# A change to a kernel

A Trainium2 kernel in Tile. Each change is traced through the code before it is run; then its result is given, and at the end why.

## The inputs

From the reference program:

~~~python
D_MODEL = 2048
BATCH = 1
SEQ = 256
DEPTH = 1
MLA_HEADS = 8
MLA_Q_RANK = 512
MLA_KV_RANK = 256
MLA_NOPE_DIM = 128
MLA_ROPE_DIM = 64
MLA_QK_DIM = MLA_NOPE_DIM + MLA_ROPE_DIM
MLA_V_DIM = 128
MLA_WIDTH = MLA_HEADS * MLA_V_DIM
ROPE_THETA = 10000.0
Q_BLOCK = 128
NEG_INF = -1e30
GLA_HEADS = 4
GLA_VALUE_DIM = D_MODEL // 2
GLA_KEY_DIM = GLA_VALUE_DIM // 2
GLA_HEAD_K = GLA_KEY_DIM // GLA_HEADS
GLA_HEAD_V = GLA_VALUE_DIM // GLA_HEADS
GLA_GATE_RANK = 16
GLA_GATE_TAU = 16.0
GLA_CHUNK = 64
MIX_WIDTH = MLA_WIDTH + GLA_VALUE_DIM
IN_SPLITS = (MLA_Q_RANK, MLA_KV_RANK, MLA_ROPE_DIM,
             GLA_KEY_DIM, GLA_KEY_DIM, GLA_VALUE_DIM, GLA_GATE_RANK, GLA_VALUE_DIM)
IN_COLS = sum(IN_SPLITS)
D_FF = -(-8 * D_MODEL // (3 * 256)) * 256
N_MOD = 6
RMS_EPS = 1e-6
N_META = 16
HEAD_DIM = 128
FOX_HEADS = 6
FOX_W = FOX_HEADS * HEAD_DIM
DIFF_HEADS = 4
DIFF_QK = 64
DIFF_V = 128
DIFF_W = DIFF_HEADS * DIFF_V
CONV_CH = 768
CONV_WIDTH = 31
D_FF_2 = 5632
O_FQ = 0
def setup_inputs(seed=0):
    out = dict(first_inputs(seed))
    for name, value in second_inputs(seed + 1).items():
        if name != "x":
            out[name + "_2"] = value
    return out
def setup_inputs(seed=0):
    import zlib
    import numpy as np
    out = dict(_drawn_inputs(seed))
    spreads = {}
    factors = {'g_pre_mix': 2.675,
     'g_post_mix': 3.994,
     'g_q': 8.0,
     'g_kv': 5.933,
     'g_gla': 13.775,
     'g_pre_ffn': 4.081,
     'g_post_ffn': 16.978,
     'b_f_2': 48.255,
     'lam_q1_2': 200.0,
     'lam_k1_2': 4.9,
     'lam_q2_2': 33.472,
     'lam_k2_2': 20.035,
     'g_sub_2': 53.874,
     'b_dw_2': 22.354,
     'ln_b_2': 119.866,
     'ln_g_2': 44.708,
     'g_pre_mix_2': 3.128,
     'g_post_mix_2': 12.417,
     'g_pre_ffn_2': 3.314,
     'g_post_ffn_2': 14.428}
    for name, (base, spread) in spreads.items():
        noise = np.random.default_rng([zlib.crc32(name.encode()), seed]).standard_normal(out[name].shape)
        drawn = base * np.exp(spread * noise) if base else spread * noise
        out[name] = __import__('jax').numpy.asarray(drawn.astype(out[name].dtype))
    for name, factor in factors.items():
        out[name] = (out[name] * factor).astype(out[name].dtype)
    return out
~~~

## The kernel

This version passes the check below. Parts that the changes do not touch are left out, as marked.

~~~python
import math
from collections import deque
from contextlib import ExitStack, contextmanager
import numpy as np
import concourse.bacc as bacc
import concourse.bass as bass
import concourse.tile as tile
from concourse import mybir
from concourse.bass_utils import run_bass_kernel_spmd
F32 = mybir.dt.float32
F32R = mybir.dt.float32r
BF16 = mybir.dt.bfloat16
# ... lines 13 to 18 left out
T = 256
D = 2048
KT = 16
NM = 16
L = T + NM
HQ = L - 14
FF = 44
# ... lines 26 to 41 left out
for _name, _w in (
# ... lines 43 to 45 left out
    ("g_sub_2", 1), ("w_dw_2", 186), ("b_dw_2", 6), ("ln_g_2", 6), ("ln_b_2", 6), ("w_ffn_conv_2", 132),
    ("inv_freq", 1), ("c", 16), ("rope_sign", 1),
):
    COLS[_name] = (_n, _w)
# ... lines 50 to 60 stand in the diff
        for s in reversed(range(len(stages))):
# ... lines 62 to 67 stand in the diff
        self.q = deque()
    def add(self, gen):
        self.q.append(gen)
    def pump(self, n=1):
        while n and self.q:
            try:
                next(self.q[0])
                n -= 1
            except StopIteration:
                self.q.popleft()
    def drain(self):
# ... lines 79 to 85 stand in the diff
        self.ctx = ctx
        self.cp = pool("const", 1)
        self.bp = pool("big", 1)
        self.wp = pool("wsplit", self.PIECES)
# ... lines 90 to 92 left out
        self.raw_pools = {"raw": (pool("raw", self.RAW), self.RAW)}
        self.n = 0
        self.items, self.next_dma, self.next_item = [], 0, 0
        self.used, self.raws, self.cur = {}, {}, None
# ... lines 97 to 104 stand in the diff
        self.n += 1
        return f"{s}_{self.n}"
    @contextmanager
    def phase(self, h2=0, h1=0, f=False, raw=0, own=None):
        old = {k: getattr(self, k, None) for k in ("p2", "p1", "fp", "pc")}
# ... lines 110 to 125 left out
        if raw:
            del self.raw_pools[own or "rawx"]
# ... lines 128 to 135 stand in the diff
    def h1(self, shape, dt=F32, s="h1"):
        return self.p1.tile(shape, dt, tag="h1", name=self.nm(s))
    def sm(self, shape, dt=F32, s="sm"):
        return self.sp.tile(shape, dt, tag="sm", name=self.nm(s))
    def const(self, shape, dt=F32, s="c", pool=None):
        return (pool or self.cp).tile(shape, dt, name=self.nm(s), tag=self.nm(s))
    def own(self, shape, dt=F32, s="own"):
        return self.const(shape, dt, s, self.pc)
    def ps(self, s="ps"):
        return self.pp.tile([128, 512], F32, tag="ps", name=self.nm(s))
    def col(self, name, i=0, n=1):
        o, w = COLS[name]
        return self.cols[:, o + i:o + i + n]
    def add_w(self, ap, pieces, pool="raw"):
        self.items.append(("w", ap, pieces, pool))
# ... lines 151 to 154 left out
    def issue_dma(self):
        while self.next_dma < min(len(self.items), self.dma_limit):
            j = self.next_dma
            _, ap, _, key = self.items[j]
            if key not in self.raw_pools:
                return
            pool, bufs = self.raw_pools[key]
# ... lines 162 to 166 left out
            raw = pool.tile([128, 2048], F32, tag="raw", name=self.nm("raw"))
            self.nc.sync.dma_start(raw[:, :n], ap)
            self.raws[j] = raw
    def split_next(self):
        nc = self.nc
        while self.cur is None:
# ... lines 173 to 180 stand in the diff
            if kind == "ada":
                self.gemv(raw, *info)
# ... lines 183 to 189 stand in the diff
        n = left.pop(0)
        hi = self.wp.tile([128, 1024], F32R, tag="whi", name=self.nm("whi"))
        lo = self.wp.tile([128, 1024], F32R, tag="wlo", name=self.nm("wlo"))
        nc.scalar.copy(hi[:, :n], raw[:, o:o + n])
        nc.vector.tensor_tensor(out=lo[:, :n], in0=raw[:, o:o + n], in1=hi[:, :n].bitcast(F32), op=ALU.subtract)
        self.cur[2] = o + n
        if not left:
            self.cur = None
# ... lines 198 to 245 stand in the diff
            self.pending_ada = None
    def gemv_first(self):
        while self.items[self.next_item][0] == "ada":
            _, _, info, key = self.items[self.next_item]
            self.gemv(self.raws.pop(self.next_item), *info)
# ... lines 251 to 272 left out
        self.nc.vector.tensor_tensor(out=a, in0=a, in1=self.col("b_ada", c, n), op=ALU.add)
    def mm3(self, ps, whi, wlo, xhi, xlo, start, stop, share=False):
        mm = self.nc.tensor.matmul
        mm(ps, whi, xhi, start=start, stop=False, skip_group_check=share)
        mm(ps, whi, xlo, start=False, stop=False, skip_group_check=share)
        mm(ps, wlo, xhi, start=False, stop=stop, skip_group_check=share)
    def split_hi_lo(self, dst, src, W, eng=None):
        self.nc.scalar.copy(dst[:, 0, :W], src)
        self.nc.vector.tensor_tensor(out=dst[:, 1, :W], in0=src, in1=dst[:, 0, :W].bitcast(F32), op=ALU.subtract)
    def rstd_from(self, ps, W, n, eps, out=None):
        nc = self.nc
        r = self.h1([128, W], s="rstd") if out is None else out
        nc.scalar.activation(r, ps, AF.Sqrt, scale=1.0 / n, bias=self.eps[eps])
        nc.vector.reciprocal(r, r)
        return r
    def plan(self):
        I = self.I
# ... lines 290 to 314 left out
        lo = len(self.items)
        for it in rest:
# ... lines 317 to 325 left out
        late = len(self.items) - 14
        self.spread(late, len(self.items) - 1, both[36:])
        self.spread(lo, late, both[:36])
# ... lines 329 to 338 stand in the diff
    def put_g2(self, it):
        c, i, j = it
        self.add_w(self.I["w_g2"][j], (1024, 1024))
# ... lines 342 to 346 left out
        for i, it in enumerate(self.items[lo:hi]):
# ... lines 348 to 352 left out
    def setup(self):
        nc, I = self.nc, self.I
# ... lines 355 to 359 left out
        self.ones = self.const([128, 128], s="ones")
# ... lines 361 to 368 left out
        self.ada = self.const([128, 96], s="ada")
# ... lines 370 to 375 left out
        nc, I = self.nc, self.I
# ... lines 377 to 380 left out
        self.ident, self.tri, self.swap, self.dup, self.swapdup = (
            k("ident"), k("tri"), k("swap"), k("dup"), k("swapdup"))
# ... lines 383 to 387 left out
        self.identb = self.const([128, 128], BF16, s="identb")
        self.maskb = self.const([128, 128], BF16, s="maskb")
# ... lines 390 to 438 left out
        x, W = self.x, T
        sides = Sides()
        with self.phase(own="mix1"):
# ... lines 442 to 458 left out
                st = self.ps("st")
# ... lines 460 to 502 left out
        hi, lo, n = self.take()
# ... lines 504 to 511 left out
        _, c, p = it
# ... lines 513 to 549 left out
    def make_h(self, xk, rstd, gcol, W, shift=None, heap=False):
# ... lines 551 to 561 left out
    def ntile(self, ps, hs, W):
        k = 0
        nk = len(hs)
        while k < nk:
            hi, lo, n = self.take()
            for j in range(n // 128):
                c = slice(j * 128, j * 128 + 128)
                self.mm3(ps, hi[:, c], lo[:, c], hs[k][:, 0, :W], hs[k][:, 1, :W], start=(k == 0), stop=(k == nk - 1))
# ... lines 570 to 590 stand in the diff
        W = T
        tiles = []
        for i in range(3):
            t = self.h2([128, 512], s="cqraw")
            (nc.vector.tensor_copy if i % 2 else nc.scalar.copy)(t, self.g1[i])
            tiles.append(t)
        raw = [tiles[i // 2][:, (i % 2) * 256:(i % 2) * 256 + 256] for i in range(6)]
        self.cq, self.ckv = [], []
        res = []
        for lo, hi, nfeat in ((0, 4, 512), (4, 6, 256)):
            st = self.ps("cst")
            for i in range(lo, hi):
                sq = self.h1([128, W], s="sq")
# ... lines 604 to 607 left out
        for lo, hi, nfeat, st in res:
# ... lines 609 to 673 left out
                def fin(t=t, t1=t1):
                    p = self.ps("sw")
                    nc.tensor.matmul(p[:, :T], self.swap, t, start=True, stop=True)
                    nc.vector.tensor_tensor(out=t, in0=p[:, :T], in1=self.sin, op=ALU.mult)
                    nc.vector.tensor_tensor(out=t1, in0=t1, in1=t, op=ALU.add)
                    self.qr[j] = t1
# ... lines 680 to 700 left out
        ts = []
# ... lines 702 to 721 left out
        S = {}
# ... lines 723 to 737 left out
        def st1(h):
            d = S[h]
            eb, enb, ek = d["eb"], d["enb"], d["ek"]
            nc.vector.scalar_tensor_tensor(out=eb, in0=self.qg[h], scalar=dks, in1=eb, op0=ALU.mult, op1=ALU.mult)
            nc.vector.tensor_tensor(out=enb, in0=self.kg[h], in1=enb, op=ALU.mult)
            nc.vector.tensor_tensor(out=ek[:, 0:192], in0=self.kg[h][:, 0:192], in1=ek[:, 0:192], op=ALU.mult)
            d["qd"] = eb
# ... lines 745 to 802 left out
        S = {}
# ... lines 804 to 821 left out
    def mla(self):
        nc = self.nc
        sc = 192 ** -0.5
        mm = nc.tensor.matmul
        S = {}
        def st0(h):
            ps = self.ps("sc")
            r = slice((h % 2) * 64, (h % 2) * 64 + 64)
            qt, kt = self.qn.pop(h), self.kn.pop(h)
            qn, kn, qr, kr = qt[:, h % 2, :T], kt[:, h % 2, :T], self.qr[h // 2], self.krot
            mm(ps[:, 0:128], qn[:, 0:128], kn[:, 0:128], start=True, stop=False)
            mm(ps[:, 0:128], qr[r, 0:128], kr[r, 0:128], start=False, stop=False)
            mm(ps[:, 0:128], self.identb, self.maskb, start=False, stop=True)
            mm(ps[:, 128:384], qn[:, 128:256], kn, start=True, stop=False)
            mm(ps[:, 128:384], qr[r, 128:256], kr[r, :], start=False, stop=False)
            mm(ps[:, 256:384], self.identb, self.maskb, start=False, stop=True)
            S[h] = dict(ps=ps)
        def st1(h):
            ps = S[h].pop("ps")
            S[h]["p"] = self.softmax(ps, ((0, 128), (128, 384)), sc)
        def st2(h):
            p = S[h].pop("p")
            pt = self.ps("pt")
            for i in range(3):
                nc.tensor.transpose(pt[:, i * 128:i * 128 + 128], p[:, i * 128:i * 128 + 128], self.ident)
            t = self.h2([128, 384], s="pT")
            nc.scalar.copy(t, pt[:, 0:384])
            S[h]["pT"] = t
        def st3(h):
            pT = S.pop(h)["pT"]
            ps = self.ps("pv")
            c = slice((h % 4) * 128, (h % 4) * 128 + 128)
            mm(ps[:, 0:256], self.vm[0][h // 4][:, c], pT[:, 0:256], start=True, stop=False)
            mm(ps[:, 128:256], self.vm[1][h // 4][:, c], pT[:, 256:384], start=False, stop=True)
            t = self.hh([128, 2, L], F32R, s="o")
            self.split_hi_lo(t, ps[:, :T], T)
            self.o[h] = t
        stages = [st0, st1, st2, st3]
# ... lines 860 to 866 left out
    def softmax(self, ps, segs, scale):
# ... lines 868 to 880 left out
        for i, (a, b) in enumerate(segs):
# ... lines 882 to 912 stand in the diff
            self.evac_f(ps, n, W, True, True)
    def evac_f(self, ps, n, W, first, last):
# ... lines 915 to 918 left out
        src = ps[:, :W] if first else f
# ... lines 920 to 926 left out
        else:
            sq = self.h1([128, W], s="sq")
            nc.scalar.activation(sq, src, AF.Square)
            nc.vector.tensor_tensor(out=self.ssq, in0=self.ssq, in1=sq, op=ALU.add)
        nc.scalar.activation(f, src, AF.Copy, scale=self.gain(n))
    def post_norm(self, W):
        st = self.ps("st")
# ... lines 934 to 941 left out
    def residual(self, W, off, stats, gain, shift=None):
# ... lines 943 to 946 left out
        st = self.ps("st2")
        sqs = []
# ... lines 949 to 978 left out
        I = self.I
# ... lines 980 to 986 left out
    def ffn_core(self, conv, gain, lead):
# ... lines 988 to 992 left out
        for pi, (j0, nj) in enumerate(PARTS):
# ... lines 994 to 1001 left out
            def evac(j, pg, pu):
# ... lines 1003 to 1023 left out
                    nc.scalar.activation(s, s, AF.Silu, bias=b[:, 0:1])
                    v.scalar_tensor_tensor(out=s, in0=u, scalar=b[:, 1:2], in1=s, op0=ALU.add, op1=ALU.mult)
# ... lines 1026 to 1032 stand in the diff
                    self.f = self.fp.tile([128, KT, HQ], F32, name=self.nm("f"), tag="f")
                    self.gain = gain
# ... lines 1035 to 1041 left out
            for n in range(KT):
                ps = self.ps("d")
                self.ntile(ps[:, :T], hid, T)
                self.evac_f(ps, n, T, pi == 0, pi == len(PARTS) - 1)
# ... lines 1046 to 1069 stand in the diff
            nc.tensor.transpose(rt[0:n, i * 128:i * 128 + 128], self.r[:, a:a + n], self.ident)
        self.rt = self.own([128, 3], s="rt")
# ... lines 1072 to 1078 stand in the diff
                ps = [self.ps("p2") for _ in range(2)]
                self.ntile2(ps, self.h, [L] * 2, [0] * 2, pump)
# ... lines 1081 to 1089 stand in the diff
        v = nc.vector
        lamv = self.h1([128, 256], s="lamv")
        nc.scalar.dma_start(lamv, self.I["lam"].partition_broadcast(128))
# ... lines 1093 to 1104 left out
    def evac2(self, what, ps):
        nc = self.nc
        kind, i = what
# ... lines 1108 to 1127 left out
        elif kind in ("fq", "dq"):
            t = self.h1([128, HQ], s="q")
            v.scalar_tensor_tensor(out=t, in0=ps[:, 14:L], scalar=128 ** -0.5 if kind == "fq" else 1.0,
                                   in1=r[:, 14:L], op0=ALU.mult, op1=ALU.mult)
            self.u[kind, i] = t
        elif kind in ("fk", "dk"):
            t = self.h1([128, L], s="k")
            v.tensor_tensor(out=t, in0=ps[:, :L], in1=r, op=ALU.mult)
            self.u[kind, i] = t
# ... lines 1137 to 1143 stand in the diff
        nc.tensor.transpose(p[:, 0:128], t[:, 16:144], self.ident)
        nc.tensor.transpose(p[:, 128:256], t[:, 144:272], self.ident)
        nc.tensor.transpose(p[0:16, 256:384], t[:, 0:16], self.ident)
        v = self.h2([128, 3, 128], s="vn")
        vf = v.rearrange("p a b -> p (a b)")
        nc.scalar.activation(vf[:, 0:128], p[:, 0:128], AF.Copy, scale=self.rt[:, 0:1])
        nc.scalar.activation(vf[:, 128:256], p[:, 128:256], AF.Copy, scale=self.rt[:, 1:2])
# ... lines 1151 to 1161 stand in the diff
        v = nc.vector
        P = slice(0, 6)
        e = self.h1([128, L], s="fe")
# ... lines 1165 to 1177 left out
        self.cum = self.own([128, L], s="cum")
        self.ncum = self.own([128, L], s="ncum")
# ... lines 1180 to 1214 stand in the diff
            nc.vector.scalar_tensor_tensor(out=ys[i], in0=ys[i], scalar=self.col("ln_g_2", i), in1=rstd,
                                           op0=ALU.mult, op1=ALU.mult)
        for i in range(6):
            nc.scalar.activation(ys[i], ys[i], AF.Silu, bias=self.col("ln_b_2", i))
        yield
        for i in range(6):
            t = self.ytile()
            self.split_hi_lo(t, ys[i], HQ)
# ... lines 1223 to 1255 stand in the diff
        tr = nc.tensor.transpose
        tr(pt[:, 0:128], p[:, 16:144], self.ident)
        tr(pt[:, 128:256], p[:, 160:288], self.ident)
        tr(pt[:, 256:384], p[:, 288:416], self.ident)
        tr(pm[0:16, 0:128], p[:, 0:16], self.ident)
        tr(pm[0:16, 128:256], p[:, 144:160], self.ident)
        t = self.h2([128, 384], s="pT")
        m = self.h1([128, 256], s="pm")
        nc.scalar.copy(t, pt[:, 0:384])
        nc.vector.tensor_copy(m[0:16, :], pm[0:16, 0:256])
        return t, m
    def fox_pv(self, h, v, pT, pm):
        nc = self.nc
        mm = nc.tensor.matmul
        ps = self.ps("fo")
        mm(ps[:, 2:258], v[:, 0], pT[:, 0:256], start=True, stop=False)
        mm(ps[:, 2:258], v[0:16, 2], pm[0:16, :], start=False, stop=False)
        mm(ps[:, 130:258], v[:, 1], pT[:, 256:384], start=False, stop=True)
        t = self.ytile()
        nc.scalar.copy(t[:, 0, 2:HQ], ps[:, 2:HQ])
        nc.vector.tensor_tensor(out=t[:, 1, 2:HQ], in0=ps[:, 2:HQ], in1=t[:, 0, 2:HQ].bitcast(F32),
                                op=ALU.subtract)
        self.y[h] = t
    def small_softmax(self, ps, n, scale):
        nc = self.nc
        v = nc.vector
        s3 = ps[0:2, 0:n * 16].rearrange("p (a b) -> p a b", b=16)
        mx = self.sm([128, 8], s="hmx")
        v.tensor_reduce(out=mx[0:2, 0:n], in_=s3, axis=AX.X, op=ALU.max)
        p = self.h1([128, n, 16], s="hp")
        v.tensor_tensor(out=p[0:2], in0=s3, in1=mx[0:2, 0:n].unsqueeze(2).to_broadcast([2, n, 16]),
                        op=ALU.subtract)
        nc.scalar.activation(p[0:2], p[0:2], AF.Exp, scale=scale)
        l = self.sm([128, 8], s="hl")
        v.tensor_reduce(out=l[0:2, 0:n], in_=p[0:2], axis=AX.X, op=ALU.add)
        v.reciprocal(l[0:2, 0:n], l[0:2, 0:n])
        return p, l
    def fox_halo(self):
        nc = self.nc
        mm = nc.tensor.matmul
        p, l = self.small_softmax(self.fhs, 6, 1.0)
        nc.vector.tensor_tensor(out=p[0:2], in0=p[0:2], in1=l[0:2, 0:6].unsqueeze(2).to_broadcast([2, 6, 16]),
                                op=ALU.mult)
        yield
        pt = self.ps("fht")
        for h in range(6):
            nc.tensor.transpose(pt[0:16, 2 * h:2 * h + 2], p[0:2, h, :], self.ident[0:2, 0:2])
        pT = self.sm([128, 12], s="hpT")
        nc.vector.tensor_copy(pT[0:16, :], pt[0:16, 0:12])
        yield
        po = self.ps("fho")
        for h in range(6):
            mm(po[:, 2 * h:2 * h + 2], self.u["fv", h][0:16, 2], pT[0:16, 2 * h:2 * h + 2], start=True, stop=True)
        for h in range(6):
            t = self.y[h]
            nc.scalar.copy(t[:, 0, 0:2], po[:, 2 * h:2 * h + 2])
            nc.vector.tensor_tensor(out=t[:, 1, 0:2], in0=po[:, 2 * h:2 * h + 2], in1=t[:, 0, 0:2].bitcast(F32),
                                    op=ALU.subtract)
        yield
    def diff(self):
        nc = self.nc
        v = nc.vector
        mm = nc.tensor.matmul
        sc = 64 ** -0.5
        S = {}
        yb = [self.h2([128, 4, 128], s="yd") for _ in range(2)]
        yh = self.h2([128, 4, 128], s="ydh")
        def st0(h):
            q, k = self.u["dq", h], self.u["dk", h]
            pss = []
            for m in range(2):
                r = slice(m * 64, m * 64 + 64)
                ps = self.ps("dsc")
                for b, (a, n) in enumerate(((0, 144), (144, 272))):
                    mm(ps[:, a:a + n], q[r, 2 + 128 * b:130 + 128 * b], k[r, 0:n], start=True, stop=False)
                    mm(ps[:, a + n - 128:a + n], self.identb, self.maskb, start=False, stop=True)
                pss.append(ps)
            S[h] = pss
        def st1(h):
# ... lines 1335 to 1359 left out
        def st2(h):
            S[h] = self.p_transpose(S[h])
        def st3(h):
            pT, pm = S.pop(h)
            vn = self.u["dv", h]
            ps = self.ps("do")
            for b in range(2):
                o = ps[:, b * 128:b * 128 + 128]
                mm(o, pm[0:16, b * 128:b * 128 + 128], vn[0:16, 2], start=True, stop=False)
                mm(o, pT[:, b * 128:b * 128 + 128], vn[:, 0], start=False, stop=(b == 0))
                if b:
# ... lines 1371 to 1377 stand in the diff
            r = slice(m * 64, m * 64 + 64)
            for h in range(4):
                o = ps[0:2, h * 16:h * 16 + 16]
                mm(o, self.u["dq", h][r, 0:2], self.u["dk", h][r, 0:16], start=True, stop=False)
                mm(o, self.identb[0:16, 14:16], self.maskb[0:16, 0:16], start=False, stop=True)
            pm_.append(ps)
        yield
        (p1, l1), (p2, l2) = [self.small_softmax(ps, 4, sc) for ps in pm_]
        v.tensor_scalar(out=l2[0:2, 0:4], in0=l2[0:2, 0:4], scalar1=self.lam[0:2], scalar2=None, op0=ALU.mult)
        for p, l in ((p1, l1), (p2, l2)):
            v.tensor_tensor(out=p[0:2], in0=p[0:2], in1=l[0:2, 0:4].unsqueeze(2).to_broadcast([2, 4, 16]),
                            op=ALU.mult)
        v.tensor_tensor(out=p1[0:2], in0=p1[0:2], in1=p2[0:2], op=ALU.subtract)
        yield
        pt = self.ps("dht")
        for h in range(4):
            nc.tensor.transpose(pt[0:16, 2 * h:2 * h + 2], p1[0:2, h, :], self.ident[0:2, 0:2])
        pT = self.sm([128, 8], s="hpT")
        v.tensor_copy(pT[0:16, :], pt[0:16, 0:8])
        yield
        po = self.ps("dho")
# ... lines 1399 to 1439 left out
    def run(self):
# ... lines 1441 to 1445 left out
        at = lambda t, o=0: (lambda k: t[:, o + k:o + k + 1])
        with self.tc.tile_pool(name="csilu", bufs=1) as cs:
            self.csilu = cs.tile([128, D], F32, name="csilu", tag="csilu")
            self.c32 = cs.tile([128, 16, 32], F32, name="c32", tag="c32")
            self.arows = cs.tile([128, 512], F32, name="arows", tag="arows")
# ... lines 1451 to 1453 left out
            with self.phase(f=True):
# ... lines 1455 to 1458 left out
                with self.phase(h2=16, h1=12):
# ... lines 1460 to 1462 left out
                    self.split_hi_lo(shift, self.ada[:, 48:64], 16)
                    self.ffn_core(False, at(mod2), self.residual(T, NM, (T, NM), at(gf), shift))
                with self.phase(h1=12):
                    self.dump("x1", self.x)
# ... lines 1467 to 1483 stand in the diff
def tiles_of(w, k_order=None):
    K, N = w.shape
    t = w.reshape(K // 128, 128, N // 128, 128).transpose(2, 1, 0, 3)
# ... lines 1487 to 1510 stand in the diff
def layouts(i):
    f = np.float32
    a = {}
    a["x"] = i["x"][0].T.reshape(16, 128, 256).transpose(1, 0, 2)
# ... lines 1515 to 1528 left out
    uq = i["w_uq"][0].reshape(512, 8, 192)
    uqs = []
    for j in range(4):
        rope = np.concatenate([uq[:, 2 * j, 128:], uq[:, 2 * j + 1, 128:]], 1)
# ... lines 1533 to 1539 stand in the diff
    ts = []
    for k, n in TILES2:
        if k == "ff":
            c = w[:, 2304:2310]
            c = np.concatenate([c] * 21 + [c[:, :2]], 1)
# ... lines 1545 to 1554 stand in the diff
        o, n = COLS[name]
        cols[:, o:o + n] = v.reshape(128, n)
    for n in ("b_ada", "g_pre_mix", "g_post_mix", "g_pre_ffn", "g_post_ffn", "g_q", "g_kv", "g_pre_mix_2",
              "g_post_mix_2", "g_pre_ffn_2", "g_post_ffn_2", "g_sub_2", "b_dw_2", "ln_g_2", "ln_b_2"):
# ... lines 1559 to 1580 left out
    I = {}
    for name, v in arrays.items():
        I[name] = nc.dram_tensor(f"in_{name}", list(v.shape), mybir.dt.from_np(v.dtype), kind="ExternalInput").ap()
# ... lines 1584 to 1597 left out
~~~

## The check

Each version is built for the chip and then run in the instruction-level simulator with its race detector on. The run must end, and the outputs must be finite and agree with the reference within bounds. A version can fail by a data race, a semaphore race, a deadlock, NaN or inf, wrong values, a read of memory that it has not written, or a refusal by the build. The simulator fills memory that was never written with NaN and refuses most reads of bytes that still belong to an earlier tile. Tile gives a tile its slot at its first write; tiles of one tag take their slots in the order in which the code first writes them, while other ready work may be reordered; a deadlock over slots is found when the kernel is built.

## Change 1, to the kernel above

~~~diff
--- before.py
+++ after.py
@@ -50,11 +50,14 @@
     _n += _w
 NCOLS = _n
 KC = {n: i * 128 for i, n in enumerate(("ident", "tri", "swap", "dup", "swapdup", "mask"))}
-TILES2 = ([("ff", 0)] + [(k, i) for i in range(6) for k in ("ca", "cg")]
-          + [(k, i) for i in range(4) for k in ("dq", "dk", "dv")]
-          + [(k, i) for i in range(6) for k in ("fq", "fk", "fv")])
-ORDER1 = list(range(8, 16)) + list(range(8))
-ORDER2 = list(range(10, 16)) + list(range(6, 10)) + list(range(6))
+TILES2 = ([("ff", 0)] + [(k, i) for i in range(6) for k in ("ca", "cg")] + [("dv", i) for i in range(4)]
+          + [(k, i) for i in range(4) for k in ("dq", "dk")] + [("fv", i) for i in range(6)]
+          + [(k, i) for i in range(6) for k in ("fq", "fk")])
+FIRST, FIRST2 = 3, 5
+EARLY1 = list(range(8, 16))
+LATE1 = list(range(8))
+EARLY2 = list(range(10, 16)) + list(range(6, 10)) + [0, 1, 2]
+LATE2 = [3, 4, 5]
 def pipe(items, stages, every=1):
     n = len(items)
     for t in range((n - 1) * every + len(stages)):
@@ -62,6 +65,22 @@
             i, rest = divmod(t - s, every)
             if rest == 0 and 0 <= i < n:
                 stages[s](items[i])
+        yield
+def stream(n, ready, stages):
+    m = len(stages)
+    at = []
+    i = 0
+    while i < n or at:
+        for s in reversed(range(m)):
+            for it in [x for x in at if x[1] == s]:
+                stages[s](it[0])
+                it[1] += 1
+        at = [x for x in at if x[1] < m]
+        if i < n and ready(i):
+            stages[0](i)
+            if m > 1:
+                at.append([i, 1])
+            i += 1
         yield
 class Sides:
     def __init__(self):
@@ -79,7 +98,7 @@
         while self.q:
             self.pump(1)
 class Kernel:
-    RAW, PIECES = 4, 4
+    RAW, PIECES = 4, 3
     def __init__(self, nc, tc, ctx, I, out, dbg=None):
         self.nc, self.tc, self.I, self.out, self.dbg = nc, tc, I, out, dbg
         pool = lambda name, bufs, **kw: ctx.enter_context(tc.tile_pool(name=name, bufs=bufs, **kw))
@@ -97,8 +116,8 @@
         self.ready = deque()
         self.deferred = []
         self.yp = None
+        self.left, self.piece = 0, None
         self.dma_limit = 1 << 30
-        self.n_ready = 0
         self.pending_ada, self.take_no, self.ada_due = None, 0, 0
         self.rx = self.const([128, L], s="rx")
     def nm(self, s):
@@ -128,8 +147,8 @@
     def h2(self, shape, dt=F32, s="h2"):
         return self.p2.tile(shape, dt, tag="h2", name=self.nm(s))
     def hid(self, i):
-        if self.yp and i < 10:
-            return self.yp.tile([128, 2, L], F32R, tag="y", name=self.nm("hid"))
+        if self.yp:
+            return self.yp.tile([128, 2, HQ], F32R, tag="y", name=self.nm("hid"))
         return self.h2([128, 2, T], F32R, s="hid")
     def hh(self, shape, dt=F32R, s="hh"):
         return self.hp.tile(shape, dt, tag="hh", name=self.nm(s))
@@ -173,8 +192,6 @@
             if self.next_item == len(self.items):
                 return False
             j = self.next_item
-            if j not in self.raws:
-                return False
             self.next_item += 1
             kind, ap, info, key = self.items[j]
             raw = self.raws.pop(j)
@@ -183,7 +200,9 @@
                 self.used[key] -= 1
                 self.issue_dma()
             elif kind == "rows":
-                self.ready.append((raw, info, key))
+                self.rows(raw, *info)
+                self.used[key] -= 1
+                self.issue_dma()
             else:
                 self.cur = [raw, list(info), 0, key]
         raw, left, o, key = self.cur
@@ -198,48 +217,38 @@
             self.used[key] -= 1
             self.issue_dma()
         self.ready.append((hi, lo, n))
-        self.n_ready += 1
         return True
     def fill(self):
-        while self.n_ready < self.PIECES - 1 and self.split_next():
+        while len(self.ready) < self.PIECES - 1 and self.split_next():
             pass
     def take(self):
-        self.rows()
-        while not self.n_ready:
-            self.split_next()
-            self.rows()
         p = self.ready.popleft()
-        self.n_ready -= 1
         self.fill()
         self.take_no += 1
         if self.pending_ada and self.take_no >= self.ada_due:
             self.finish_ada()
         return p
-    def rows(self):
+    def rows(self, raw, v, j):
         mm = self.nc.tensor.matmul
-        while self.ready and isinstance(self.ready[0][1], tuple):
-            raw, (v, j), key = self.ready.popleft()
-            last = j == (15 if v > 0 else 3)
-            if j == 0:
-                self.pa = self.ps("pa")
-            for g in range(4):
-                mm(self.pa[32 * g:32 * g + 32, :], self.c32[:, j if v > 0 else 4 * j + g, :],
-                   raw[:, 512 * g:512 * g + 512], start=(j == 0), stop=last, skip_group_check=True)
-            self.used[key] -= 1
-            self.issue_dma()
-            if last:
-                self.nc.scalar.copy(self.arows, self.pa)
-                def fin(v=v):
-                    ps = self.ps("pa2")
-                    n, c = (4, v * 16) if v > 0 else (1, -4 * v)
-                    for i in range(4):
-                        mm(ps[:, i:4 * n:4], self.arows[:, i * 128:i * 128 + 128],
-                           self.ident[:, 0:128:32] if v > 0 else self.ones[:, 0:1],
-                           start=(i == 0), stop=True, skip_group_check=True)
-                    self.nc.vector.tensor_tensor(out=self.ada[:, c:c + 4 * n], in0=ps[:, 0:4 * n],
-                                                 in1=self.col("b_ada", c, 4 * n), op=ALU.add)
-                self.pending_ada = fin
-                self.ada_due = self.take_no + 2
+        last = j == (15 if v > 0 else 3)
+        if j == 0:
+            self.pa = self.ps("pa")
+        for g in range(4):
+            mm(self.pa[32 * g:32 * g + 32, :], self.c32[:, j if v > 0 else 4 * j + g, :],
+               raw[:, 512 * g:512 * g + 512], start=(j == 0), stop=last, skip_group_check=True)
+        if last:
+            self.nc.scalar.copy(self.arows, self.pa)
+            def fin(v=v):
+                ps = self.ps("pa2")
+                n, c = (4, v * 16) if v > 0 else (1, -4 * v)
+                for i in range(4):
+                    mm(ps[:, i:4 * n:4], self.arows[:, i * 128:i * 128 + 128],
+                       self.ident[:, 0:128:32] if v > 0 else self.ones[:, 0:1],
+                       start=(i == 0), stop=True, skip_group_check=True)
+                self.nc.vector.tensor_tensor(out=self.ada[:, c:c + 4 * n], in0=ps[:, 0:4 * n],
+                                             in1=self.col("b_ada", c, 4 * n), op=ALU.add)
+            self.pending_ada = fin
+            self.ada_due = self.take_no + 2
     def finish_ada(self):
         if self.pending_ada:
             self.pending_ada()
@@ -329,10 +338,8 @@
         n = len(self.items)
         self.ffn_items("")
         self.spread(n + 2, n + 28, [self.ada_item(5, j) for j in range(16)])
-        for i in range(21):
-            for c in range(2):
-                self.add_w(I["w_in2"][i, c], (1024, 1024))
-        self.add_w(I["w_in2_last"], (1024, 1024))
+        for i in range(43):
+            self.add_w(I["w_in2"][i], (1024, 1024))
         for n in range(KT):
             self.add_w(I["w_out2"][n], (1024, 1024))
         self.ffn_items("2")
@@ -570,21 +577,26 @@
                 k += 1
     def ntile2(self, outs, hs, W, offs, pump=None, lead=None):
         m = len(outs)
+        left = 0
         if lead:
             next(lead)
             next(lead)
             hs = self.h
-        for k in range(0, KT, 8 // m):
-            hi, lo, _ = self.take()
-            for i in range(8 // m):
-                for t, (ps, w, off) in enumerate(zip(outs, W, offs)):
-                    c = slice((i * m + t) * 128, (i * m + t) * 128 + 128)
-                    h = hs[k + i]
-                    self.mm3(ps[:, :w], hi[:, c], lo[:, c], h[:, 0, off:off + w], h[:, 1, off:off + w],
-                             start=(k + i == 0), stop=(k + i == KT - 1))
-            if pump:
-                pump()
-            if lead:
+        for k in range(KT):
+            h = hs[k]
+            for t, (ps, w, off) in enumerate(zip(outs, W, offs)):
+                if not left:
+                    hi, lo, n = self.take()
+                    left = n // 128
+                    c0 = 0
+                c = slice(c0, c0 + 128)
+                self.mm3(ps[:, :w], hi[:, c], lo[:, c], h[:, 0, off:off + w], h[:, 1, off:off + w],
+                         start=(k == 0), stop=(k == KT - 1))
+                left -= 1
+                c0 += 128
+                if pump and not left:
+                    pump()
+            if lead and k % 2:
                 next(lead, None)
     def mla_pre(self):
         nc = self.nc
@@ -882,31 +894,36 @@
             nc.vector.tensor_scalar(out=p[:, a:b], in0=p[:, a:b], scalar1=l[:, i:i + 1], scalar2=None, op0=ALU.mult)
         return p
     def out_proj_a(self, sides, src, W):
-        order = ORDER1 if W == T else ORDER2
         self.pss = [self.ps("o") for _ in range(4)]
-        self.half(src, order[:8], W, True, sides)
+        self.part(src, EARLY1 if W == T else EARLY2, W, True, sides)
         for s in sides:
             s.drain()
-    def half(self, src, ks, W, first, sides=()):
+    def part(self, src, ks, W, first, sides=()):
+        i = 0
         for n in range(4):
-            hi, lo, _ = self.take()
-            for i, k in enumerate(ks):
-                s = slice(i * 128, i * 128 + 128)
+            for k in ks:
+                if self.left == 0:
+                    self.piece = self.take()
+                    self.left = 8
+                s = slice((8 - self.left) * 128, (9 - self.left) * 128)
+                hi, lo, _ = self.piece
                 x = src[k]
                 self.mm3(self.pss[n][:, :W], hi[:, s], lo[:, s], x[:, 0, :W], x[:, 1, :W],
-                         start=(first and i == 0), stop=(not first and i == 7))
-                if i % 2:
+                         start=(first and k == ks[0]), stop=(not first and k == ks[-1]))
+                self.left -= 1
+                i += 1
+                if i % 4 == 0:
                     self.flush()
                     for sd in sides:
                         sd.pump(1)
             if not first:
                 self.evac_f(self.pss[n], n, W, True, True)
     def out_proj_b(self, src, W, gain):
-        order = ORDER1 if W == T else ORDER2
+        early, late = (EARLY1, LATE1) if W == T else (EARLY2, LATE2)
         self.f = self.fp.tile([128, KT, HQ], F32, name=self.nm("f"), tag="f")
         self.gain = gain
-        self.half(src, order[8:], W, False)
-        hs = [src[i] for i in order]
+        self.part(src, late, W, False)
+        hs = [src[i] for i in early + late]
         for n in range(4, KT):
             ps = self.ps("o")
             self.ntile(ps[:, :W], hs, W)
@@ -1026,7 +1043,7 @@
                 pend.append(s)
             j = j0
             while j < j0 + nj:
-                m = 2 if j == 0 else 1
+                m = FIRST if j == 0 else 1
                 pss = [self.ps("gu") for _ in range(2 * m)]
                 self.ntile2(pss, self.h, [WG, WU] * m, [0, d if conv else 0] * m, lead=lead if j == 0 else None)
                 if j == 0:
@@ -1046,24 +1063,20 @@
     def ytile(self):
         if self.h is None:
             return self.hh([128, 2, L], s="y")
-        self.ny = getattr(self, "ny", 0) + 1
-        return self.yp.tile([128, 2, L], F32R, tag="y", name=self.nm("y"))
+        return self.yp.tile([128, 2, HQ], F32R, tag="y", name=self.nm("y"))
     def dump(self, name, ap):
         if self.dbg is not None and name in self.dbg:
             self.nc.sync.dma_start(self.dbg[name], ap)
     def in_proj2_first(self, lead):
-        self.first = [self.ps("p2") for _ in range(4)]
-        self.ntile2(self.first, self.h, [L] * 4, [0] * 4, lead=lead)
+        self.first = [self.ps("p2") for _ in range(FIRST2)]
+        self.ntile2(self.first, self.h, [L] * FIRST2, [0] * FIRST2, lead=lead)
     def in_proj2(self):
-        self.sa, self.sb = Sides(), Sides()
+        self.sa, self.sb, self.sc = Sides(), Sides(), Sides()
         self.y = [None] * 16
         self.u = {}
-        tick = [0]
         def pump():
-            tick[0] += 1
-            if tick[0] % 2:
-                self.sa.pump(1)
-            self.sb.pump(1)
+            for sd in (self.sc, self.sb, self.sa):
+                sd.pump(1)
         rt = self.ps("rt")
         for i, (a, n) in enumerate(((16, 128), (144, 128), (0, 16))):
             nc = self.nc
@@ -1072,7 +1085,7 @@
         nc.vector.tensor_copy(self.rt[:, 0:2], rt[:, 0:256:128])
         nc.vector.tensor_copy(self.rt[0:16, 2:3], rt[0:16, 256:257])
         i = 0
-        while i < 42:
+        while i < len(TILES2):
             if i == 0:
                 ps, self.first = self.first, None
             else:
@@ -1081,9 +1094,6 @@
             for t, p in enumerate(ps):
                 self.evac2(TILES2[i + t], p)
             i += len(ps)
-        ps = self.ps("p2")
-        self.ntile(ps[:, :L], self.h, L)
-        self.evac2(TILES2[42], ps)
         self.h = None
     def lambda_(self):
         nc = self.nc
@@ -1137,7 +1147,7 @@
         else:
             t = self.h1([128, L], s="vT")
             nc.scalar.copy(t, ps[:, :L])
-            self.sb.add(self.vnat(kind, i, t))
+            (self.sb if kind == "dv" else self.sc).add(self.vnat(kind, i, t))
     def vnat(self, kind, i, t):
         nc = self.nc
         p = self.ps("vt")
@@ -1151,11 +1161,9 @@
         nc.scalar.activation(vf[0:16, 256:384], p[0:16, 256:384], AF.Copy, scale=self.rt[0:16, 2:3])
         self.u[kind, i] = v
         yield
-        if kind == "fv":
-            self.sb.add(self.fox(i))
-            if i == 5:
-                self.sb.add(self.fox_halo())
-        elif i == 3:
+        if kind == "fv" and i == 5:
+            self.sc.add(self.fox())
+        if kind == "dv" and i == 3:
             self.sb.add(self.diff())
     def forget(self, t):
         nc = self.nc
@@ -1180,35 +1188,44 @@
         v.tensor_copy(self.cum[P], a[P])
         v.tensor_scalar(out=self.ncum[P], in0=a[P], scalar1=-1.0, scalar2=None, op0=ALU.mult)
     def conv(self, i, u):
-        nc = self.nc
-        y = self.tmpc[i] if hasattr(self, "tmpc") else None
+        v = self.nc.vector
         if i == 0:
-            self.tmpc = [self.h1([128, HQ], s="cv") for _ in range(6)]
-            y = self.tmpc[0]
+            self.tmpc = []
+        y = [self.h1([128, HQ], s="cv") for _ in range(2)]
+        self.tmpc.append(y[0])
         w = lambda k: self.col("w_dw_2", i * 31 + k)
-        nc.vector.tensor_scalar(out=y, in0=u[:, 0:HQ], scalar1=w(0), scalar2=None, op0=ALU.mult)
-        for k in range(1, 31):
-            nc.vector.scalar_tensor_tensor(out=y, in0=u[:, k:k + HQ], scalar=w(k), in1=y, op0=ALU.mult, op1=ALU.add)
-            if k % 6 == 0:
+        for k in range(31):
+            x, t = u[:, k:k + HQ], y[k % 2]
+            if k < 2:
+                v.tensor_scalar(out=t, in0=x, scalar1=w(k), scalar2=None, op0=ALU.mult)
+            else:
+                v.scalar_tensor_tensor(out=t, in0=x, scalar=w(k), in1=t, op0=ALU.mult, op1=ALU.add)
+            if k % 3 == 2:
                 yield
-        nc.vector.tensor_scalar(out=y, in0=y, scalar1=self.col("b_dw_2", i), scalar2=None, op0=ALU.add)
+        v.scalar_tensor_tensor(out=y[0], in0=y[0], scalar=self.col("b_dw_2", i), in1=y[1], op0=ALU.add, op1=ALU.add)
     def conv_norm(self):
         nc = self.nc
         ys = self.tmpc
+        yield
+        yield
         st = self.ps("mu")
         for i in range(6):
             nc.tensor.matmul(st[:, :HQ], self.ones, ys[i], start=(i == 0), stop=(i == 5))
         mu = self.h1([128, HQ], s="mu")
         nc.scalar.activation(mu, st[:, :HQ], AF.Copy, scale=1.0 / 768)
         yield
-        st = self.ps("var")
+        sqs = []
         for i in range(6):
             nc.vector.tensor_tensor(out=ys[i], in0=ys[i], in1=mu, op=ALU.subtract)
             sq = self.h1([128, HQ], s="sq")
             nc.scalar.activation(sq, ys[i], AF.Square)
-            nc.tensor.matmul(st[:, :HQ], self.ones, sq, start=(i == 0), stop=(i == 5))
+            sqs.append(sq)
             if i % 2:
                 yield
+        st = self.ps("var")
+        for i in range(6):
+            nc.tensor.matmul(st[:, :HQ], self.ones, sqs[i], start=(i == 0), stop=(i == 5))
+        yield
         rstd = self.rstd_from(st[:, :HQ], HQ, 768, 1e-6)
         yield
         for i in range(6):
@@ -1223,33 +1240,37 @@
             self.y[10 + i] = t
             if i % 2:
                 yield
-    def fox(self, h):
+    def fox(self):
         nc = self.nc
         mm = nc.tensor.matmul
-        q, k, v = self.u["fq", h], self.u["fk", h], self.u["fv", h]
-        e = self.ident[0:6, h:h + 1]
-        ps = self.ps("fs")
-        for b, (a, n) in enumerate(((0, 144), (144, 272))):
-            qs = slice(2 + 128 * b, 130 + 128 * b)
-            o = ps[:, a:a + n]
-            mm(o, q[:, qs], k[:, 0:n], start=True, stop=False)
-            mm(o, self.cum[0:6, 16 + 128 * b:144 + 128 * b], e.to_broadcast([6, n]), start=False, stop=False)
-            mm(o, e.to_broadcast([6, 128]), self.ncum[0:6, 0:n], start=False, stop=False)
-            mm(ps[:, a + n - 128:a + n], self.identb, self.maskb, start=False, stop=True)
-        if h == 0:
-            self.fhs = self.ps("fhs")
-        o = self.fhs[0:2, h * 16:h * 16 + 16]
-        mm(o, q[:, 0:2], k[:, 0:16], start=True, stop=False)
-        mm(o, self.cum[0:6, 14:16], e.to_broadcast([6, 16]), start=False, stop=False)
-        mm(o, e.to_broadcast([6, 2]), self.ncum[0:6, 0:16], start=False, stop=False)
-        mm(o, self.identb[0:16, 14:16], self.maskb[0:16, 0:16], start=False, stop=True)
-        yield
-        p = self.softmax(ps, ((0, 144), (144, 416)), 1.0)
-        yield
-        pT, pm = self.p_transpose(p)
-        yield
-        self.fox_pv(h, v, pT, pm)
-        yield
+        S = {}
+        self.fhs = self.ps("fhs")
+        def st0(h):
+            q, k = self.u["fq", h], self.u["fk", h]
+            e = self.ident[0:6, h:h + 1]
+            ps = self.ps("fs")
+            for b, (a, n) in enumerate(((0, 144), (144, 272))):
+                qs = slice(2 + 128 * b, 130 + 128 * b)
+                o = ps[:, a:a + n]
+                mm(o, q[:, qs], k[:, 0:n], start=True, stop=False)
+                mm(o, self.cum[0:6, 16 + 128 * b:144 + 128 * b], e.to_broadcast([6, n]), start=False, stop=False)
+                mm(o, e.to_broadcast([6, 128]), self.ncum[0:6, 0:n], start=False, stop=False)
+                mm(ps[:, a + n - 128:a + n], self.identb, self.maskb, start=False, stop=True)
+            o = self.fhs[0:2, h * 16:h * 16 + 16]
+            mm(o, q[:, 0:2], k[:, 0:16], start=True, stop=False)
+            mm(o, self.cum[0:6, 14:16], e.to_broadcast([6, 16]), start=False, stop=False)
+            mm(o, e.to_broadcast([6, 2]), self.ncum[0:6, 0:16], start=False, stop=False)
+            mm(o, self.identb[0:16, 14:16], self.maskb[0:16, 0:16], start=False, stop=True)
+            S[h] = ps
+            del self.u["fq", h], self.u["fk", h]
+        def st1(h):
+            S[h] = self.softmax(S[h], ((0, 144), (144, 416)), 1.0)
+        def st2(h):
+            S[h] = self.p_transpose(S[h])
+        def st3(h):
+            self.fox_pv(h, self.u["fv", h], *S.pop(h))
+        yield from stream(6, lambda h: ("fk", h) in self.u, [st0, st1, st2, st3])
+        yield from self.fox_halo()
     def p_transpose(self, p):
         nc = self.nc
         pt, pm = self.ps("pt"), self.ps("pm")
@@ -1371,7 +1392,7 @@
                     mm(o, pT[:, 256:384], vn[:, 1], start=False, stop=True)
             for b in range(2):
                 (nc.scalar.copy if b else v.tensor_copy)(yb[b][:, h], ps[:, b * 128:b * 128 + 128])
-        yield from pipe(range(4), [st0, st1, st2, st3])
+        yield from stream(4, lambda h: ("dk", h) in self.u, [st0, st1, st2, st3])
         pm_ = []
         for m in range(2):
             ps = self.ps("dhs")
@@ -1467,17 +1488,17 @@
                     self.dump("ada", self.ada)
                     self.in_proj2_first(self.residual(T, NM, (L, 0), lambda k: self.col("g_pre_mix_2", k)))
                     self.dump("x2", self.x)
-        with self.tc.tile_pool(name="y", bufs=10) as self.yp:
-            with self.phase(h2=12, h1=24, own="mix2"):
+        with self.tc.tile_pool(name="y", bufs=15) as self.yp:
+            with self.phase(h2=14, h1=26, own="mix2"):
                 self.lambda_()
                 self.in_proj2()
-                self.out_proj_a([self.sa, self.sb], self.y, HQ)
+                self.out_proj_a([self.sc, self.sb, self.sa], self.y, HQ)
             g = lambda n: (lambda k: self.col(n, k))
             with self.phase(f=True):
                 with self.phase(h1=14):
                     self.out_proj_b(self.y, HQ, g("g_post_mix_2"))
                     self.y = None
-                with self.phase(h2=6, h1=14):
+                with self.phase(h1=14):
                     self.ffn_core(True, g("g_post_ffn_2"), self.residual(HQ, 14, (HQ, 14), g("g_pre_ffn_2")))
                     self.dump("h2a", self.x)
                     self.final()
@@ -1487,24 +1508,21 @@
     return t if k_order is None else t[:, :, k_order]
 def cols_of(v):
     return v.reshape(-1, 128).T
-def out_layout(w, order):
-    t = tiles_of(w, order)
-    r = t.reshape(16, 128, 16 * 128).copy()
-    half = t[0:4].reshape(4, 128, 2, 8, 128)
-    for h in range(2):
-        for c in range(2):
-            r[2 * h + c] = half[2 * c:2 * c + 2, :, h].transpose(1, 0, 2, 3).reshape(128, 2048)
-    return r
+def out_layout(w, early, late):
+    t = tiles_of(w)
+    b = [t[n, :, k] for ks in (early, late) for n in range(4) for k in ks]
+    b += [t[n, :, k] for n in range(4, 16) for k in early + late]
+    return blocks(b)
+def blocks(b):
+    return np.stack(b, 1).reshape(128, len(b) // 16, 2048).transpose(1, 0, 2)
 def pair_layout(ts):
-    m = len(ts)
-    t = np.stack(ts, 2)
-    return t.reshape(128, m, 2048).transpose(1, 0, 2)
+    return blocks([t[:, k] for k in range(16) for t in ts])
 def ffn_layout(p, gate, up, down):
     g, u = tiles_of(gate), tiles_of(up)
     d = tiles_of(down)
-    gu = [pair_layout([g[0], u[0], g[1], u[1]]).reshape(2, 2, 128, 2048)]
-    gu += [pair_layout([g[j], u[j]])[None] for j in range(2, FF)]
-    out = {f"gu{p}": np.concatenate(gu)}
+    gu = [pair_layout([t[j] for j in range(FIRST) for t in (g, u)])]
+    gu += [pair_layout([g[j], u[j]]) for j in range(FIRST, FF)]
+    out = {f"gu{p}": np.concatenate(gu).reshape(FF, 2, 128, 2048)}
     for i, (j0, nj) in enumerate(PARTS):
         out[f"down{p}_{i}"] = d[:, :, j0:j0 + nj].reshape(16, 128, nj * 128)
     return out
@@ -1533,7 +1551,7 @@
         t = tiles_of(np.concatenate([uq[:, 2 * j, :128], uq[:, 2 * j + 1, :128], rope], 1))
         uqs.append(t.transpose(1, 0, 2, 3).reshape(128, 1536))
     a["w_uq"] = np.stack(uqs)
-    a["w_out"] = out_layout(i["w_out"][0], ORDER1)
+    a["w_out"] = out_layout(i["w_out"][0], EARLY1, LATE1)
     a.update(ffn_layout("", i["w_ffn_gate"][0], i["w_ffn_up"][0], i["w_ffn_down"][0]))
     w = i["w_in_2"][0]
     base = dict(fq=0, fk=768, fv=1536, dq=2310, dk=2822, dv=3334, ca=3846, cg=4614)
@@ -1545,10 +1563,8 @@
         else:
             c = w[:, base[k] + 128 * n:base[k] + 128 * n + 128]
         ts.append(tiles_of(c)[0])
-    w2 = [pair_layout(ts[0:4]).reshape(2, 2, 128, 2048)]
-    a["w_in2"] = np.concatenate(w2 + [pair_layout(ts[n:n + 2])[None] for n in range(4, 42, 2)])
-    a["w_in2_last"] = ts[42].reshape(128, 2048)
-    a["w_out2"] = out_layout(i["w_out_2"][0], ORDER2)
+    a["w_in2"] = np.concatenate([pair_layout(ts[:FIRST2])] + [pair_layout(ts[n:n + 2]) for n in range(FIRST2, 43, 2)])
+    a["w_out2"] = out_layout(i["w_out_2"][0], EARLY2, LATE2)
     a.update(ffn_layout("2", i["w_gate_2"][0], i["w_up_2"][0], i["w_down_2"][0]))
     cols = np.zeros((128, NCOLS), f)
     def put(name, v):
~~~

### Trace

1. The diff, hunk by hunk.
- TILES2 is reordered (dv ahead of dq/dk, fv ahead of fq/fk). FIRST, FIRST2, EARLY1/2 and LATE1/2 replace ORDER1/2. `pipe` keeps its yield and `stream` is new.
- PIECES goes 4 to 3 (tags whi, wlo). `left`/`piece` are added and `n_ready` is removed.
- `hid` and `ytile` take [128,2,HQ] from tag y.
- `split_next` loses its `j not in self.raws` guard, and `rows` runs at split time (PSUM pa).
- w_in2 becomes 43 items.
- `ntile2` consumes eight-block pieces, k outer.
- `half` becomes `part`, with a piece carried between calls.
- The ffn first group is 3 pairs, the in_proj2 first group 5 tiles.
- Sides gain `sc`. vnat, conv, conv_norm, fox and diff are restaged.
- Pools: y 10 to 15, h2 12 to 14, h1 24 to 26, last ffn phase without h2.
- Host layouts go through `blocks`.

2. Do the weight layouts match the consumers? `pair_layout` emits block k-major, then t. `ntile2` loops k, then t. In_proj2 first: 16*5 = 80 blocks, 10 pieces, 5 raws. Then 19 pairs of 32 blocks give 38 raws, and 5+38 = 43 = `range(43)`. FFN: 96 blocks give 6 raws, 41 pairs give 82, total 88 = FF*2. `left` is zero at the end of every call. This closes.

3. Out projection blocks: EARLY2 has 6+4+3 = 13 entries, so the early part is 52 blocks and the late part 12. 52/8 leaves a piece with four blocks; `self.left` and `self.piece` carry it into `out_proj_b`, where 4+8 finishes it. Nothing printed between calls `take`. With 3 slots, one held piece and two ready ones fit, and the next split is coded after the held piece's last use only at the following `take`. Closed.

4. Could `self.raws.pop(j)` raise? Formerly "rows" entries kept their raw slot until `take`, so splitting could outrun the DMAs. Now `self.rows(raw, *info)` is followed at once by `self.used[key] -= 1` and `issue_dma()`, and a weight frees its slot when `left` empties. The limit tests in the left-out lines and `dma_limit` changes cannot be seen; the printed lines show no miss.

5. The Trainium skill's PSUM page gives eight banks per partition. The number of slots of `pp` is left out, but st is read early by the lead. No cycle shows.

6. When does each `y` entry exist? Pump calls: 19 pairs times 4 pieces = 76 ticks per side.
- conv yields at k=2,5,...,29, 10 ticks each, 60 for six. conv_norm yields twice, then after mu, three times for squares, after var, after rstd, after Silu, and three times for outputs: 12. Total 72, below 76 if nothing else sits ahead on that side (the adding lines are left out). y[10..15] are then made before out_proj.
- diff: dk3 arrives at pair 9 (0-based); four stream ticks and the halo finish within the following pairs.
- Each pair that follows gives 4 ticks, so y[6..9] are present.

7. Are there enough y slots? Six conv, four diff, and fox 0 to 4 make 15 before `self.h = None`. Item 5's fk arrives in the last evac2, so its `ytile` goes to hh. 15 slots hold 15 tiles. Closed.

8. Fox timing. fv4 and fv5 evacuate after pair 12. During pair 13, the third `sc` tick ends fv5's vnat and adds `fox`. fk0 arrives at the end of pair 13, so pair 14 runs st0, st1, st2, st3 of item 0, one per pump. Item 4 (fk4 after pair 17) runs its four stages in pair 18. So y[0] to y[4] exist when `out_proj_a` begins. Item 5 has run nothing.

9. What do those tiles contain? `fox_pv` writes `t[:, 0, 2:HQ]` and `t[:, 1, 2:HQ]`. Columns 0 and 1 are written only by `fox_halo`: `nc.scalar.copy(t[:, 0, 0:2], po[:, 2 * h:2 * h + 2])` and the matching subtract. `fox` now ends with `yield from stream(6, ...)` and then `yield from self.fox_halo()`, so the halo follows st3 of item 5.

10. Who reads those columns, and when? `out_proj_a` is called with `self.y, HQ`, and `part` multiplies by `x[:, 0, :W]`, `x[:, 1, :W]` with W = 258, columns 0 and 1 included. Run n = 0: blocks i = 0..5 use k = 10..15, i = 6..9 use k = 6..9, and the eleventh block uses k = 0. Pumping happens when `i % 4 == 0` after increment: after 4 and after 8 blocks. So before k = 0 `sc` has advanced two ticks: st0(5), then st1(5). The eleventh block reads y[0][:, 0, 0:258].

11. Could something have filled columns 0:2 earlier? `ytile` only allocates; `fox_pv` starts at 2; `flush` is left out, but the printed halo generator is the only printed writer for fox entries and it sits behind four stream ticks plus its own three segments. The `s.drain()` loop comes after `part`. After 12 blocks there are three ticks, so k = 1 and k = 2 fare the same. The old order put 10..15, 6, 7 in the first half and left all fox entries to `out_proj_b`, after the drain; that cover is gone for 0, 1, 2.

12. Does the tracking close it? Tile orders conflicting accesses by code order. The halo write is coded later than the matmul, so it becomes a write that waits for the read; it cannot be moved before it. The read on the first trip is therefore of two columns, hi and lo, that no instruction has written under this tile. The bytes belonged to whatever pool used the area before (csilu or an earlier phase), or were never written.

13. Space and remaining operands: y tiles shrink per tile (272 to 258 columns) while the count grows; the total cannot be formed because several pool sizes are left out. conv's two accumulators are Vector ops on SBUF, the last one joining y[0] and y[1] with the bias scalar, legal as the Vector page describes two-input ops.

14. Weighing: layouts, slots and staging close. The read of y[0..2] columns 0:2 ahead of the halo is fixed by code order on every schedule, and would surface as a refused read of another tile's or unwritten bytes. Forecast: an unwritten read.

Verdict before the run: it reads memory that it has not written, or goes out of bounds (chance of passing: 7 in 100).

### Result

The version read memory that it had not written, or went out of bounds.

~~~text
RuntimeError: Attempt to read data for sbuf tensor y_2279_15948 (id: 1865) accessed memory that's potentially conflicting with
  - f_872_4792 (line 1050, 
~~~

## Trying a fix

Steps 9 to 12 found this fault; `y_2279_15948` is likely one of `y[0]` to `y[2]`, with unwritten columns still lying over `f_872_4792` (line 1050; the message is cut). Heads 0 to 2 need their halo before `out_proj_a`; a drain there would end the overlap.

~~~diff
--- before.py
+++ after.py
@@ -1270,6 +1270,9 @@
         def st3(h):
             self.fox_pv(h, self.u["fv", h], *S.pop(h))
+            if h == 2:
+                for _ in self.fox_halo(0, 3):
+                    pass
         yield from stream(6, lambda h: ("fk", h) in self.u, [st0, st1, st2, st3])
-        yield from self.fox_halo()
+        yield from self.fox_halo(3, 6)
     def p_transpose(self, p):
         nc = self.nc
@@ -1312,22 +1315,23 @@
         v.reciprocal(l[0:2, 0:n], l[0:2, 0:n])
         return p, l
-    def fox_halo(self):
+    def fox_halo(self, a, b):
         nc = self.nc
         mm = nc.tensor.matmul
-        p, l = self.small_softmax(self.fhs, 6, 1.0)
-        nc.vector.tensor_tensor(out=p[0:2], in0=p[0:2], in1=l[0:2, 0:6].unsqueeze(2).to_broadcast([2, 6, 16]),
+        n = b - a
+        p, l = self.small_softmax(self.fhs[:, a * 16:b * 16], n, 1.0)
+        nc.vector.tensor_tensor(out=p[0:2], in0=p[0:2], in1=l[0:2, 0:n].unsqueeze(2).to_broadcast([2, n, 16]),
                                 op=ALU.mult)
         yield
         pt = self.ps("fht")
-        for h in range(6):
+        for h in range(n):
             nc.tensor.transpose(pt[0:16, 2 * h:2 * h + 2], p[0:2, h, :], self.ident[0:2, 0:2])
         pT = self.sm([128, 12], s="hpT")
-        nc.vector.tensor_copy(pT[0:16, :], pt[0:16, 0:12])
+        nc.vector.tensor_copy(pT[0:16, 0:2 * n], pt[0:16, 0:2 * n])
         yield
         po = self.ps("fho")
-        for h in range(6):
-            mm(po[:, 2 * h:2 * h + 2], self.u["fv", h][0:16, 2], pT[0:16, 2 * h:2 * h + 2], start=True, stop=True)
-        for h in range(6):
-            t = self.y[h]
+        for h in range(n):
+            mm(po[:, 2 * h:2 * h + 2], self.u["fv", a + h][0:16, 2], pT[0:16, 2 * h:2 * h + 2], start=True, stop=True)
+        for h in range(n):
+            t = self.y[a + h]
             nc.scalar.copy(t[:, 0, 0:2], po[:, 2 * h:2 * h + 2])
             nc.vector.tensor_tensor(out=t[:, 1, 0:2], in0=po[:, 2 * h:2 * h + 2], in1=t[:, 0, 0:2].bitcast(F32),
~~~

By `st3(2)`, `fhs` holds heads 0 to 2 and `y[0]` to `y[2]` exist, so their columns 0:2 are written before `out_proj_a` is coded. Heads 3 to 5 are still finished by the drain before `out_proj_b`. The new risks are a Vector read of `fhs` between matmul groups, which Tile orders by bank, and short-lived PSUM, `h1` and `sm` tiles added at `st3(2)`. A later hidden fault remains possible. Chance of passing: 80 in 100.

The patched version passed the check.

The run confirms the cure on the simulator; the patched version was not run on a chip. The halo of heads 0 to 2 is coded inside `st3(2)`, so their columns 0:2 are written before `out_proj_a` reads them. It gives up the yields between that halo's segments, which now fall in one pump tick; the early order and the side overlap stay. By the printed lines, the halo of heads 3 to 5 is coded on the seventh `sc` tick, inside `part` and ahead of the drain, and only `out_proj_b` reads those heads.

## Why change 1 failed

The rule is the check's: for most reads, bytes must have been written under the tile that is read, not just by an earlier tile, and that holds for each column an operand covers, not for the tile as a whole.

In the original kernel `ORDER2` kept every fox entry in the second half, behind the drain, so `fox_halo` was coded before any matmul read those columns.

A chip would be harmed: the matmul is coded before the halo write, so it would multiply stale bytes into two columns (not run).

The trace in hindsight. The forecast was right. Steps 9 to 11 decided it: before the eleventh block `sc` has made two ticks, while the halo write comes on the seventh. Recounted, pair 18 does end st3(4), and the 52 early blocks, 72 conv ticks and 15 y slots stand. The message names an f tile, which fits the "earlier phase" of step 12. Steps 4, 5, 6 and 13 rest partly on left-out lines; the patched version ran to the end without a failure there, and no second fault showed.

To carry over. When a change moves a read earlier or a write later, check for each tile concerned that every column the consumer reads, not just the tile, is written in code order before that read; where a generator codes the write, count its ticks up to the read.
